# A change to a kernel

A Trainium2 kernel in Tile for eight cores. Each change is traced through the code before it is run; then its result is given, and at the end why.

## The inputs

From the reference program:

~~~python
D_MODEL = 4096
BATCH = 1
SEQ = 256
DEPTH = 1
D_MIX = D_MODEL
D_POOL = D_MIX // 4
D_ATTN = D_MIX // 2
D_SSM = D_MIX - D_POOL - D_ATTN
POOL_WINDOWS = (2, 4, 8, 16)
N_POOL_GROUPS = len(POOL_WINDOWS)
POOL_GROUP = D_POOL // N_POOL_GROUPS
HEAD_DIM = 128
N_HEADS = D_ATTN // HEAD_DIM
Q_BLOCK = 128
SSM_GROUP = 16
N_SSM_GROUPS = D_SSM // SSM_GROUP
SSM_STATE = 64
D_IN = 2 * D_POOL + 4 * D_ATTN + 2 * D_SSM
EPS = 1e-6
kernel_name = "hybrid_pool_stickbreak_s5_parallel"
_SPLIT_SIZES = (D_POOL, D_POOL, D_ATTN, D_ATTN, D_ATTN, D_ATTN, D_SSM, D_SSM)
_SPLIT_OFFSETS = tuple(int(v) for v in np.cumsum(_SPLIT_SIZES)[:-1])
_drawn_inputs = setup_float32
def setup_float32(seed: int = 0) -> dict:
    key = jax.random.key(0)
    ks = jax.random.split(key, 20)
    f32 = jnp.float32
    nrm = lambda k, shape, s: jax.random.normal(k, shape, f32) * s
    n_idx = jnp.arange(SSM_STATE, dtype=f32)
    return {
        "x": jax.random.normal(ks[0], (BATCH, SEQ, D_MODEL), f32),
        "ln_g": 1.0 + nrm(ks[1], (DEPTH, D_MODEL), 0.02),
        "w_in": nrm(ks[2], (DEPTH, D_MODEL, D_IN), D_MODEL ** -0.5),
        "w_pool": nrm(ks[3], (DEPTH, N_POOL_GROUPS, POOL_GROUP, POOL_GROUP), POOL_GROUP ** -0.5),
        "pool_scale": 1.0 + nrm(ks[4], (DEPTH, D_POOL), 0.1),
        "lam_re": -0.5 + nrm(ks[5], (DEPTH, N_SSM_GROUPS, SSM_STATE), 0.01),
        "lam_im": math.pi * n_idx + nrm(ks[6], (DEPTH, N_SSM_GROUPS, SSM_STATE), 0.01),
        "log_dt": jax.random.uniform(ks[7], (DEPTH, N_SSM_GROUPS), f32,
                                     math.log(1e-3), math.log(1e-1)),
        "b_re": nrm(ks[8], (DEPTH, N_SSM_GROUPS, SSM_STATE, SSM_GROUP), (2 * SSM_GROUP) ** -0.5),
        "b_im": nrm(ks[9], (DEPTH, N_SSM_GROUPS, SSM_STATE, SSM_GROUP), (2 * SSM_GROUP) ** -0.5),
        "c_re": nrm(ks[10], (DEPTH, N_SSM_GROUPS, SSM_GROUP, SSM_STATE), (2 * SSM_STATE) ** -0.5),
        "c_im": nrm(ks[11], (DEPTH, N_SSM_GROUPS, SSM_GROUP, SSM_STATE), (2 * SSM_STATE) ** -0.5),
        "d_skip": nrm(ks[12], (DEPTH, D_SSM), 1.0),
        "w_glu": nrm(ks[13], (DEPTH, D_SSM, 2 * D_SSM), D_SSM ** -0.5),
        "b_glu": nrm(ks[14], (DEPTH, 2 * D_SSM), 0.01),
        "branch_g": 1.0 + nrm(ks[15], (DEPTH, D_MIX), 0.02),
        "w_out": nrm(ks[16], (DEPTH, D_MIX, D_MODEL), (2 * DEPTH * D_MIX) ** -0.5),
        "final_g": 1.0 + nrm(ks[17], (D_MODEL,), 0.02),
    }
def setup_float32(seed=0):
    import zlib
    import numpy as np
    out = dict(_drawn_inputs(seed))
    spreads = {}
    factors = {'ln_g': 4.689,
     'pool_scale': 2.977,
     'lam_re': 64.0,
     'lam_im': 41.112,
     'log_dt': 41.944,
     'b_re': 57.328,
     'b_im': 57.784,
     'c_re': 58.176,
     'c_im': 58.624,
     'b_glu': 29.004,
     'branch_g': 20.529,
     'final_g': 8.168}
    for name, (base, spread) in spreads.items():
        noise = np.random.default_rng([zlib.crc32(name.encode()), seed]).standard_normal(out[name].shape)
        drawn = base * np.exp(spread * noise) if base else spread * noise
        out[name] = __import__('jax').numpy.asarray(drawn.astype(out[name].dtype))
    for name, factor in factors.items():
        out[name] = (out[name] * factor).astype(out[name].dtype)
    return out
def setup_inputs():
    return {k: jnp.asarray(v).astype(jnp.bfloat16) for k, v in setup_float32(0).items()}
~~~

## The kernel

This version passes the check below. Parts that the changes do not touch are left out, as marked.

~~~python
import numpy as np
import ml_dtypes
from contextlib import ExitStack
from concourse import bass, mybir, replica_groups
from concourse.libnrt import PhysicalAddress, get_dma_mask_from_physical
N_CORES = 8
EPS = 1e-6
ACT = mybir.ActivationFunctionType
ALU = mybir.AluOpType
AX = mybir.AxisListType
BF = mybir.dt.bfloat16
F32 = mybir.dt.float32
EN = mybir.EngineType
SHARD = ("core_a", "core_b", "hbm")
PAIRED = ("core_b", "hbm", "core_a")
def blk(c):
    return 2 * (c % 4) + c // 4
def input_shard_spec():
    return {
        "w_out": (None, None, SHARD),
        "pool_scale": (None, PAIRED),
        "d_skip": (None, PAIRED),
        "lam_re": (None, PAIRED, None),
        "lam_im": (None, PAIRED, None),
        "log_dt": (None, PAIRED),
        "b_re": (None, PAIRED, None, None),
        "b_im": (None, PAIRED, None, None),
        "c_re": (None, PAIRED, None, None),
        "c_im": (None, PAIRED, None, None),
        "w_pool": (None, ("core_b", "hbm"), None, "core_a"),
        "final_g": (SHARD,),
    }
def _consts():
    i = np.arange(128)
    strict = (i[:, None] < i[None, :]).astype(np.float32)
    ones = np.ones((128, 128), np.float32)
    mask = np.concatenate([strict, ones, strict], axis=1)
    negtri = -(i[:, None] >= i[None, :]).astype(np.float32)
    neginf = np.where(strict > 0, 0.0, -1e30).astype(np.float32)
    parity = np.stack([((i // 16) % 2 == 0), ((i // 16) % 2 == 1)], axis=1).astype(np.float32)
    pad = np.zeros((128, 6), np.float32)
    c = np.concatenate([mask, negtri, -ones, neginf, parity, pad], axis=1)
    band = np.zeros((4, 256, 256), np.float32)
    for g, w in enumerate((2, 4, 8, 16)):
        for l in range(256):
            lo = max(0, l - w + 1)
            band[g, lo : l + 1, l] = 1.0 / min(l + 1, w)
            band[g, l, l] -= 1.0
    return c.astype(ml_dtypes.bfloat16), band.astype(ml_dtypes.bfloat16)
class Peers:
    def __init__(self, arm):
        self.arm = arm
        self.rank = arm.logical % N_CORES
        self.base = arm.logical - self.rank
    def phys(self, rank):
        return replica_groups.logical_to_physical_core_id(self.base + rank, self.arm.node_id_4)
    def send(self, cc, rank, out, in_, sem):
        dst = self.phys(rank)
        pa = PhysicalAddress.from_phys(dst, node_id=self.arm.node_id_4)
        cc.remote_dma(out, in_, remote_sem=sem, pid=pa.pnc, routing_id=pa.rid,
                      dma_engine_mask=get_dma_mask_from_physical(self.arm.pa.phys, dst))
    def inc(self, src, dst):
        return bin(get_dma_mask_from_physical(self.phys(src), self.phys(dst))).count("1")
def kernel(tc, ins, outs):
    nc = tc.nc
    V, S, G, T, SP = nc.vector, nc.scalar, nc.gpsimd, nc.tensor, nc.sync
    cnp, bnp = _consts()
    const_d = nc.inline_tensor(cnp, name="consts")
    band_d = nc.inline_tensor(bnp, name="bands")
    eye_d = nc.inline_tensor(np.eye(128, dtype=np.float32), name="eye32")
    groups = [list(range(N_CORES))]
    x = ins["x"]
    w_in = ins["w_in"]
    with ExitStack() as es:
        pool = es.enter_context(tc.sbuf_pool(name="sb", bufs=1))
        psA = es.enter_context(tc.psum_pool(name="psA", bufs=3))
        psT = es.enter_context(tc.psum_pool(name="psT", bufs=2))
        psM = es.enter_context(tc.psum_pool(name="psM", bufs=3))
        es.enter_context(tc.manual_schedule(engines={EN.PE, EN.DVE, EN.Activation, EN.Pool}))
        def sb(shape, dt, name):
            return pool.tile(shape, dt, name=name, tag=name)
        def acc(name):
            return psA.tile([128, 512], F32, name=name, tag="acc")
        def misc(name):
            return psM.tile([128, 512], F32, name=name, tag="misc")
        def tps(name):
            return psT.tile([128, 1024], BF, name=name, tag="tp")
        def tpf(name):
            return psT.tile([128, 512], F32, name=name, tag="tp")
        m1 = sb([128, 512], BF, "m1")
        r1 = sb([128, 8, 512], BF, "r1")
        m2 = sb([128, 256 + 6], F32, "m2")
        r2 = sb([128, 8, 256 + 6], F32, "r2")
        m2b = m2[:, 0:256].bitcast(BF)
        r2b = r2[:].bitcast(BF)
        m3 = [sb([128, 256], BF, f"m3{h}") for h in range(2)]
        gsl = sb([128, 2, 256], BF, "gsl")
        gsw = sb([128, 2, 256], BF, "gsw")
        m4 = [sb([128, 258], F32, f"m4{t}") for t in range(2)]
        xn = pool.tile([128, 2, 4096], BF, name="xn", tag="xn")
        xv = x[0].rearrange("(t p) d -> p t d", p=128)
        def load_x(j):
            SP.dma_start(out=xn[:, :, j * 512:(j + 1) * 512], in_=xv[:, :, j * 512:(j + 1) * 512])
        load_x(0)
        lrows = sb([32, 128], BF, "lrows")
        S.dma_start(out=lrows[:], in_=ins["ln_g"][0].rearrange("(r c) -> r c", c=128))
        pid = SP.partition_id()
        pblk = (pid % 4) * 2 + pid // 4
        identt = sb([128, 128], BF, "identt")
        ident = identt[:]
        G.memset(ident, 0.0)
        G.affine_select(out=ident, in_=ident, pattern=[[-1, 128]], compare_op=ALU.not_equal, fill=1.0, base=0, channel_multiplier=1)
        rows = sb([10, 128], BF, "rows")
        G.dma_start(out=rows[0:4, :], in_=ins["lam_re"][0].rearrange("(j q) p -> j (q p)", q=2))
        G.dma_start(out=rows[4:8, :], in_=ins["lam_im"][0].rearrange("(j q) p -> j (q p)", q=2))
        ldt = sb([4, 2], BF, "ldt")
        G.dma_start(out=ldt[:], in_=ins["log_dt"][0].rearrange("(j q) -> j q", q=2))
        G.dma_start(out=rows[8:9, :], in_=ins["pool_scale"][:, :])
        G.dma_start(out=rows[9:10, :], in_=ins["d_skip"][:, :])
        tim = sb([128, 256], F32, "tim")
        G.iota(tim[:], [[1, 256]], base=0, channel_multiplier=0, allow_small_or_imprecise_dtypes=True)
        bld = [sb([128, 4, 16], BF, f"bld{i}") for i in range(2)]
        cld = [sb([128, 64], BF, f"cld{i}") for i in range(2)]
        for i, nm in enumerate(("b_re", "b_im")):
            G.dma_start(out=bld[i][:], in_=ins[nm][0].rearrange("(j q) p c -> (q p) j c", q=2))
        for i, nm in enumerate(("c_re", "c_im")):
            G.dma_start(out=cld[i][:], in_=ins[nm][0].rearrange("g c p -> (g c) p"))
        cst = sb([128, cnp.shape[1]], BF, "cst")
        G.dma_start(out=cst[:], in_=const_d[:, :])
        mask = cst[:, 0:384]
        negtri = cst[:, 384:512]
        negone = cst[:, 512:640]
        neginf = cst[:, 640:768]
        parity = cst[:, 768:770]
        eye32 = sb([128, 128], F32, "eye32")
        G.dma_start(out=eye32[:], in_=eye_d[:, :])
        bnat = [sb([128, 4, 2, 16], BF, f"bnat{i}") for i in range(2)]
        for i in range(2):
            G.memset(bnat[i][:], 0.0)
        paced = []
        def pace(inst, depth):
            if len(paced) >= depth:
                tc.add_manual_dep(inst.ins, paced[-depth].ins.name,
                                  mybir.DependencyInfo(mybir.DependencyClass.Sync, mybir.DependencyReason.DATA),
                                  reason="short DMA queues beside the exchanges")
            paced.append(inst)
        wt = {}
        wqk = pool.tile([128, 2, 32, 256], BF, name="wqk", tag="wqk")
        def load_w(name, first, width, chunk):
            t = wqk[:, "qk".index(name)] if name in ("q", "k") else (
                pool.tile([128, 32, 128], BF, name="w_" + name, tag="w128", bufs=2) if width == 128
                else pool.tile([128, 32, 256], BF, name="w_" + name, tag="w256", bufs=2))
            wt[name] = t
            def one(c):
                return SP.dma_start(
                    out=t[:, c * chunk:(c + 1) * chunk, :],
                    in_=w_in[0, c * chunk * 128:(c + 1) * chunk * 128, bass.ds(first, width)]
                    .rearrange("(t p) n -> p t n", p=128),
                )
            return one
        def load_all(name, first, width, ch, depth):
            ld = load_w(name, first, width, ch)
            for j in range(32 // ch):
                pace(ld(j), depth)
        lq = load_w("q", pid * 256 + 2048, 256, 4)
        lk = load_w("k", pid * 256 + 4096, 256, 4)
        for j in range(8):
            lq(j)
            lk(j)
            for i in ((1, 2) if j == 0 else (j + 2,)):
                if i < 8:
                    load_x(i)
# ... lines 173 to 175 left out
        rowsL = sb([6, 128], BF, "rowsL")
        SP.dma_start(out=rowsL[0:1, :], in_=ins["branch_g"][:, bass.ds(pblk * 128, 128)])
        SP.dma_start(out=rowsL[1:2, :], in_=ins["branch_g"][:, bass.ds(pblk * 128 + 3072, 128)])
        SP.dma_start(out=rowsL[2:4, :], in_=ins["branch_g"][0, bass.ds(pid * 256 + 1024, 256)].rearrange("(r c) -> r c", c=128))
        SP.dma_start(out=rowsL[4:5, :], in_=ins["b_glu"][:, bass.ds(pblk * 128, 128)])
        SP.dma_start(out=rowsL[5:6, :], in_=ins["b_glu"][:, bass.ds(pblk * 128 + 1024, 128)])
        band = sb([128, 2, 256], BF, "band")
        SP.dma_start(out=band[:], in_=band_d[bass.ds(pid % 4, 1), :, :].rearrange("o (t p) l -> p (o t) l", p=128))
        load_all("g", (pid // 4) * (11264 - 1024) + (pid % 4) * 256 + 1024, 256, 4, 4)
        wpool = sb([128, 2, 128], BF, "wpool")
        SP.dma_start(out=wpool[:], in_=ins["w_pool"][0, 0].rearrange("(t p) d -> p t d", p=128))
        wglu = sb([128, 8, 2, 128], BF, "wglu")
        for i in range(2):
            pace(SP.dma_start(out=wglu[:, :, i, :], in_=ins["w_glu"][0, :, bass.ds(pblk * 128 + 1024 * i, 128)].rearrange("(t p) n -> p t n", p=128)), 3)
        load_all("ag", pid * 256 + 8192, 256, 4, 3)
        fg = sb([128, 512], BF, "fg")
        wo = pool.tile([128, 32, 512], BF, name="wo", tag="wqk")
        wov = ins["w_out"][0].rearrange("(t p) n -> p t n", p=128)
        for a in (0, 2, 4, 6, 24, 26, 28, 30, 8, 10, 12, 14, 16, 18, 20, 22):
            pace(SP.dma_start(out=wo[:, a:a + 2, :], in_=wov[:, a:a + 2, :]), 3)
            if a == 30:
                SP.dma_start(out=fg[:], in_=ins["final_g"][:].partition_broadcast(128))
        junkA = sb([128, 512], BF, "junkA")
        junkV = sb([128, 512], BF, "junkV")
        warmt = sb([128, 256], BF, "warmt")
        warm = warmt[:]
        V.memset(warm, 0.0)
        epsh = sb([128, 8], F32, "epsh")
        V.memset(epsh[:], -0.5)
        onesf = sb([128, 128], F32, "onesf")
        V.memset(onesf[:], 1.0)
        halfpi = sb([128, 1], F32, "halfpi")
        V.memset(halfpi[:], float(np.float32(np.pi / 2)))
        ones1 = sb([128, 1], BF, "ones1")
        V.memset(ones1[:], 1.0)
        dpid = V.partition_id()
        wps = misc("warm")
        def warmup(n):
            for _ in range(n):
                T.matmul(wps[:, 0:256], warm[:, 0:128], warm, start=True, stop=True, skip_group_check=True)
        warmup(12)
        xT = sb([128, 32, 256], BF, "xT")
        ssx = sb([128, 2, 8], F32, "ssx")
        lng = sb([128, 32], F32, "lng")
        accQ = acc("accQ")
        accK = acc("accK")
        def transposes(j):
            halves = [tps(f"xt{j}"), misc(f"xs{j}")[:].bitcast(BF)]
            if j == 0:
                lps = misc("lps")[:, 0:32].bitcast(BF)
                T.transpose(lps[:, 0:32], lrows[:, :], ident[0:32, 0:32])
                V.tensor_copy(lng[:], lps[:, 0:32])
            for i in range(4):
                for t in range(2):
                    T.transpose(halves[i // 2][:, (i % 2 * 2 + t) * 128:(i % 2 * 2 + t + 1) * 128],
                                xn[:, t, (j * 4 + i) * 128:(j * 4 + i + 1) * 128], ident)
            for i in range(2):
                kt = j * 4 + i
                V.tensor_scalar(xT[:, kt, :], halves[0][:, i * 256:(i + 1) * 256], lng[:, kt:kt + 1], None, ALU.mult)
                S.activation(xT[:, kt + 2, :], halves[1][:, i * 256:(i + 1) * 256], ACT.Copy, scale=lng[:, kt + 2:kt + 3])
        def squares(j):
            S.activation(junkA[:], xn[:, 0, j * 512:(j + 1) * 512], ACT.Square, accum_out=ssx[:, 0, j:j + 1])
            V.scalar_tensor_tensor(junkV[:], xn[:, 1, j * 512:(j + 1) * 512], 1.0, xn[:, 1, j * 512:(j + 1) * 512],
                                   ALU.mult, ALU.mult, accum_out=ssx[:, 1, j:j + 1])
        def qk(j):
            for i in range(4):
                kt = j * 4 + i
                for a, nm in ((accQ, "q"), (accK, "k")):
                    for h in range(2):
                        T.matmul(a[:, h * 256:(h + 1) * 256], wt[nm][:, kt, h * 128:(h + 1) * 128], xT[:, kt, :],
                                 start=(kt == 0 and h == 0), stop=(kt == 31), skip_group_check=True)
# ... lines 247 to 252 left out
        def s4(n):
            return sb([128, 4], F32, "s4" + n)[:]
        hx, th, f, k1, em, er, den, cr, ci, s1, c1, sn, cs, t1, t2 = (
            s4(n) for n in ("hx", "th", "f", "k1", "em", "er", "den", "cr", "ci", "s1", "c1", "sn", "cs", "t1", "t2"))
        MAGIC = 12582912.0
        TWO_PI = 2 * np.pi
        C1 = 6.28125
        C2 = float(np.float32(TWO_PI - C1))
        PI_S = 3.1415925
        angk = pool.tile([128, 2, 4, 256], F32, name="angk", tag="r3")
# ... lines 263 to 267 left out
        def s5_inputs():
            for i in range(2):
                for q in range(2):
                    V.tensor_copy(bnat[i][q * 64:(q + 1) * 64, :, q, :], bld[i][q * 64:(q + 1) * 64, :, :])
                    V.tensor_scalar(cnat[i][:, q, :], cld[i][:], parity[:, q:q + 1], None, ALU.mult)
# ... lines 273 to 309 left out
        xres = sb([128, 2, 512], BF, "xres")
# ... lines 311 to 337 left out
        accU = acc("accU")
        def su(lo, hi):
            for kt in range(lo, hi):
                T.matmul(accU[:, 0:256], wt["su"][:, kt, :], xT[:, kt, :], start=(kt == 0), stop=(kt == 31))
# ... lines 342 to 357 left out
        BT = sb([128, 2, 128], BF, "BT")
        CT = sb([128, 2, 128], F32, "CT")
# ... lines 360 to 385 left out
        ssm = pool.tile([128, 16, 2, 256], BF, name="ssm", tag="xn")
        yps = misc("yps")
        states = {}
        def bu(j):
            bp = tpf(f"bu{j}")
            for i in range(2):
                T.matmul(bp[:, i * 256:(i + 1) * 256], BT[32 * j:32 * j + 32, i, :], uT[32 * j:32 * j + 32, :],
                         start=(i == 0), stop=True, skip_group_check=True)
            S.activation(ssm[:, j].rearrange("p i t -> p (i t)"), bp[:], ACT.Copy)
# ... lines 395 to 410 left out
        def yj(j):
            for i in range(2):
                T.matmul(yps[32 * j:32 * j + 32, 0:256], Cc[i][:, 32 * j:32 * j + 32], states[j][:, i, :],
                         start=(i == 0), stop=(i == 1), skip_group_check=True)
# ... lines 415 to 431 left out
        for h in range(2):
            T.matmul(sc[h][:, 0:256], kT[:, h, 0:128], qT[:, h, :], start=True, stop=False, skip_group_check=True)
            T.matmul(sc[h][:, 256:384], kT[:, h, 128:256], qT[:, h, 128:256], start=False, stop=False, skip_group_check=True)
            sp = sps[h]
            S.activation(sp[:], sc[h][:, 0:384], ACT.Softplus)
            G.tensor_tensor(sp[:], sp[:], mask, ALU.mult)
            G.tensor_copy(spm[h][:], sp[:])
            G.tensor_tensor(spl[h][:], sp[:], spm[h][:], ALU.subtract)
        v = sb([128, 2, 256], BF, "v")
        for t in range(2):
            S.activation(v[:, t, :], accV[:, t * 256:(t + 1) * 256], ACT.Copy, scale=rs[:, t:t + 1])
        accP = acc("accP")
        for kt in range(32):
            for t in range(2):
                T.matmul(accP[:, t * 128:(t + 1) * 128], xT[:, kt, t * 128:(t + 1) * 128], wt["px"][:, kt, :],
                         start=(kt == 0 and t == 0), stop=(kt == 31), skip_group_check=True)
            if kt == 9:
                yj(0)
# ... lines 450 to 452 left out
        for t in range(2):
            S.activation(px[:, t, :], accP[:, t * 128:(t + 1) * 128], ACT.Copy, scale=rs[:, t:t + 1])
        def proj_cm(a, name, h, lo, hi, first):
            for kt in range(lo, hi):
                T.matmul(a[:, h * 256:(h + 1) * 256], wt[name][:, kt, h * 128:(h + 1) * 128], xT[:, kt, :],
                         start=(kt == 0 and first), stop=(kt == 31), skip_group_check=True)
        r3 = pool.tile([128, 8, 2, 256], BF, name="r3", tag="r3")
        with tc.collective(replica_groups=groups, sems=5,
                           shared_outs=[r1[:], r2[:], r3[:], gsw[:]]) as cc:
            e1, e2, e3a, e3b, eg = cc.sems
            accG = acc("accG")
            proj_cm(accG, "g", 0, 0, 6, True)
            pps = tpf("pps")
            T.matmul(pps[:, 0:256], px[:, 0, :], band[:, 0, :], start=True, stop=False, skip_group_check=True)
            T.matmul(pps[:, 128:256], px[:, 1, :], band[:, 1, 128:256], start=False, stop=True, skip_group_check=True)
            S.activation(m1[:, 0:256], pps[:, 0:256], ACT.Copy)
            yj(2)
            proj_cm(accG, "g", 0, 6, 16, True)
            yj(3)
            ysum = sb([128, 256], F32, "ysum")
            V.scalar_tensor_tensor(ysum[:], uT[:], dskip, yps[:, 0:256], ALU.mult, ALU.add)
            S.activation(m1[:, 256:512], ysum[:], ACT.Gelu_apprx_tanh)
            n = cc.remote_dma_broadcast_einops(r1[:], m1[:], remote_sem=e1, repeat="R p f -> S p R f")
            cc.wait_inc(e1, n, acquire=[r1[:]])
            proj_cm(accG, "g", 0, 16, 24, True)
            wts = [sb([128, 384], BF, f"wts{h}") for h in range(2)]
            for h in range(2):
                for part in (spm[h], spl[h]):
                    T.matmul(sc[h][:, 0:256], negtri, part[:, 0:256], start=False, stop=False, skip_group_check=True)
                    T.matmul(sc[h][:, 128:256], negone, part[:, 256:384], start=False, stop=False, skip_group_check=True)
                    T.matmul(sc[h][:, 256:384], negtri, part[:, 256:384], start=False, stop=False, skip_group_check=True)
                T.matmul(sc[h][:, 0:128], ident, neginf, start=False, stop=False, skip_group_check=True)
                T.matmul(sc[h][:, 256:384], ident, neginf, start=False, stop=True, skip_group_check=True)
                S.activation(wts[h][:], sc[h][:, 0:384], ACT.Exp)
            proj_cm(accG, "g", 0, 24, 32, True)
            proj_cm(accG, "g", 1, 0, 10, False)
            vpl = misc("vpl")[:, 0:8].bitcast(BF)
            T.transpose(vpl[:, 0:6], rowsL[:, :], ident[0:6, 0:6])
            vecL = sb([128, 6], F32, "vecL")
            V.tensor_copy(vecL[:], vpl[:, 0:6])
# ... lines 493 to 495 left out
            hbg = sb([128, 1], F32, "hbg")
            V.tensor_scalar(hbg[:], bg, 0.5, None, ALU.mult)
            yaps = tpf("yaps")
            for h in range(2):
                T.matmul(yaps[:, h * 256:(h + 1) * 256], v[:, 0, h * 128:(h + 1) * 128], wts[h][:, 0:256],
                         start=(h == 0), stop=False, skip_group_check=True)
                T.matmul(yaps[:, h * 256 + 128:(h + 1) * 256], v[:, 1, h * 128:(h + 1) * 128], wts[h][:, 256:384],
                         start=False, stop=True, skip_group_check=True)
            proj_cm(accG, "g", 1, 10, 32, False)
            yat = sb([128, 2, 256], F32, "yat")
            V.tensor_copy(yat[:].rearrange("p h q -> p (h q)"), yaps[:])
            sqa = sb([128, 2, 256], BF, "sqa")
            S.activation(sqa[:], yat[:], ACT.Square)
            gl = sb([128, 2, 256], F32, "gl")
            V.tensor_tensor(gl[:], accG[:].rearrange("p (h t) -> p h t", h=2), rsb[:, None, :].to_broadcast([128, 2, 256]), ALU.mult)
            S.activation(gsl[:], gl[:], ACT.Silu)
            for arm in tc.SwitchCoreId([EN.Pool]):
                me = Peers(arm)
                r, branch = me.rank, me.rank // 4
                for h in range(2):
                    me.send(cc, r % 4 + 4 * h, gsw[:, branch, :], gsl[:, h, :], eg)
                cc.wait_inc(eg, me.inc(r % 4, r) + me.inc(r % 4 + 4, r), acquire=[gsw[:]])
            pg = sb([128, 2, 256], BF, "pg")
            for i in range(2):
                V.tensor_copy(pg[:, i, :], r1[:, bass.ds(dpid % 4 + 4 * i, 1), 0:256].rearrange("p o t -> p (o t)"))
            mps = misc("mps")
            for i in range(2):
                T.matmul(mps[:, 0:256], wpool[:, i, :], pg[:, i, :], start=(i == 0), stop=(i == 1))
            ypl = sb([128, 256], F32, "ypl")
            V.tensor_scalar(ypl[:], mps[:, 0:256], pscale, None, ALU.mult)
            sqp = sb([128, 256], BF, "sqp")
            S.activation(sqp[:], ypl[:], ACT.Square)
            gps = misc("gps")
            for i in (1, 0):
                for r in range(8):
                    T.matmul(gps[:, i * 256:(i + 1) * 256], wglu[:, blk(r), i, :], r1[:, r, 256:512],
                             start=(r == 0 and i == 1), stop=(r == 7), skip_group_check=True)
            sgt = sb([128, 256], F32, "sgt")
            S.activation(sgt[:], gps[:, 256:512], ACT.Tanh, scale=0.5, bias=hbg[:])
            V.tensor_scalar(sgt[:], sgt[:], 0.5, 0.5, ALU.mult, ALU.add)
            yss = sb([128, 256], F32, "yss")
            V.scalar_tensor_tensor(yss[:], gps[:, 0:256], bv, sgt[:], ALU.add, ALU.mult)
            sqs = sb([128, 256], BF, "sqs")
            S.activation(sqs[:], yss[:], ACT.Square)
            V.scalar_tensor_tensor(m2b[:, 0:256], ypl[:], g_pool, gsw[:, 0, :], ALU.mult, ALU.mult)
            V.scalar_tensor_tensor(m2b[:, 256:512], yss[:], g_ssm, gsw[:, 1, :], ALU.mult, ALU.mult)
            accA = [acc(f"accA{h}") for h in range(2)]
            def agate(h, lo, hi):
                for kt in range(lo, hi):
                    T.matmul(accA[h][:, 0:256], wt["ag"][:, kt, h * 128:(h + 1) * 128], xT[:, kt, :], start=(kt == 0), stop=(kt == 31))
            def agate_out(h):
                gla = pool.tile([128, 256], F32, name=f"gla{h}", tag="gla", bufs=2)
                V.tensor_tensor(gla[:], accA[h][:, 0:256], rsb[:], ALU.mult)
                sla = pool.tile([128, 256], F32, name=f"sla{h}", tag="sla", bufs=2)
                S.activation(sla[:], gla[:], ACT.Silu)
                V.scalar_tensor_tensor(m3[h][:], yat[:, h, :], g_attn[h], sla[:], ALU.mult, ALU.mult)
                e3 = (e3a, e3b)[h]
                n = cc.remote_dma_broadcast_einops(r3[:, :, h, :], m3[h][:], remote_sem=e3, repeat="R p f -> S p R f")
                cc.wait_inc(e3, n, acquire=[r3[:, :, h, :]])
            agate(0, 0, 16)
            ssp = misc("ssp")
            for t in range(2):
                tsl = slice(t * 128, (t + 1) * 128)
                T.matmul(ssp[:, t * 3:t * 3 + 1], sqp[:, tsl], ones1[:], start=(t == 0), stop=True, skip_group_check=True)
                T.matmul(ssp[:, t * 3 + 1:t * 3 + 2], sqs[:, tsl], ones1[:], start=False, stop=True, skip_group_check=True)
                for h in range(2):
                    T.matmul(ssp[:, t * 3 + 2:t * 3 + 3], sqa[:, h, tsl], ones1[:], start=False, stop=(h == 1), skip_group_check=True)
            V.tensor_copy(m2[:, 256:262], ssp[:, 0:6])
            n = cc.remote_dma_broadcast_einops(r2[:], m2[:], remote_sem=e2, repeat="R p f -> S p R f")
            cc.wait_inc(e2, n, acquire=[r2[:]])
            r4w = pool.tile([128, 2, 8, 258], F32, name="r4w", tag="w256", bufs=2)
            G.memset(r4w[:], 0.0)
            V.memset(m4[0][:, 257:258], 0.0)
            agate(0, 16, 32)
            agate_out(0)
            sst = sb([128, 6], F32, "sst")
            V.tensor_reduce(sst[:], r2[:, :, 256:262].rearrange("p r c -> p c r"), AX.X, ALU.add)
            scl = sb([128, 2, 3], F32, "scl")
            sstv = sst[:].rearrange("p (t b) -> p t b", t=2)
            V.tensor_scalar(scl[:, :, 0:2], sstv[:, :, 0:2], 1.0 / 1024, EPS, ALU.mult, ALU.add)
            V.tensor_scalar(scl[:, :, 2:3], sstv[:, :, 2:3], 1.0 / 2048, EPS, ALU.mult, ALU.add)
            bsc = sb([128, 6], F32, "bsc")
            agate(1, 0, 32)
            G.tensor_tensor(bsc[:], scl[:].rearrange("p t b -> p (t b)"), epsh[:, 0:6], ALU.pow)
            agate_out(1)
        r4 = [r4w[:, t] for t in range(2)]
        r4b = [r.bitcast(BF) for r in r4]
        fin2 = pool.tile([128, 2, 8, 512], BF, name="fin2", tag="xn")
        o = [sb([128, 512], F32, f"o{t}") for t in range(2)]
        with tc.collective(replica_groups=groups, sems=2, shared_outs=[r4w[:]]) as ce:
            def proj(bank, src, cols=slice(0, 512)):
                for i, (l, kt) in enumerate(src):
                    T.matmul(bank[:, cols], l, wo[:, kt, cols], start=(i == 0), stop=(i == len(src) - 1), skip_group_check=True)
            def attn(t):
                return [(r3[:, r, h, t * 128:(t + 1) * 128], 8 + 2 * r + h) for h in range(2) for r in range(8)]
            def pooled(t):
                return [(r2b[:, r, t * 128:(t + 1) * 128], blk(r)) for r in range(8)]
            def ssmed(t):
                return [(r2b[:, r, 256 + t * 128:256 + (t + 1) * 128], 24 + blk(r)) for r in range(8)]
            def add(t, bank, b, prev, cols=slice(0, 512)):
                V.scalar_tensor_tensor(o[t][:, cols], bank[:, cols], bsc[:, t * 3 + b:t * 3 + b + 1], prev, ALU.mult, ALU.add)
            def message(t, cols, ss):
                S.activation(junkA[:, cols], o[t][:, cols], ACT.Square, accum_out=ss)
                V.tensor_tensor(m4[t][:, cols.start // 2:cols.stop // 2].bitcast(BF), o[t][:, cols], fg[:, cols], ALU.mult)
            def send(t, words, sent):
                for arm in tc.SwitchCoreId([EN.Pool]):
                    me = Peers(arm)
                    me.send(ce, 0, r4w[:, t, me.rank, words], m4[t][:, words], ce.sems[t])
                    if words.stop == 258 and me.rank == 0:
                        ce.wait_inc(ce.sems[t], sum(me.inc(r, 0) for r in range(N_CORES)) * sent, acquire=[r4[t]])
            def store(t):
                fs = sb([128, 1], F32, f"fs{t}")
                V.tensor_reduce(fs[:], r4[t][:, :, 256:258], AX.XY, ALU.add)
                V.tensor_scalar(fs[:], fs[:], 1.0 / 4096, EPS, ALU.mult, ALU.add)
                rst = sb([128, 1], F32, f"rst{t}")
                G.tensor_tensor(rst[:], fs[:], epsh[:, 0:1], ALU.pow)
                for b, on_act in ((0, False), (2, True), (4, False), (6, False)):
                    fin, src = fin2[:, t, b:b + 2], r4b[t][:, b:b + 2, 0:512]
                    if on_act:
                        S.activation(fin, src, ACT.Copy, scale=rst[:])
                    else:
                        V.tensor_scalar(fin, src, rst[:], None, ALU.mult)
                    SP.dma_start(out=outs[0][0, t * 128:(t + 1) * 128, b * 512:(b + 2) * 512], in_=fin.rearrange("p r c -> p (r c)"))
            op = [acc("op0"), acc("op1")]
            os_ = [misc("os0"), misc("os1")]
            oa0 = misc("oa0")
            proj(op[0], pooled(0))
            add(0, op[0], 0, xres[:, 0, :])
            proj(os_[0], ssmed(0))
            add(0, os_[0], 1, o[0][:])
            proj(op[1], pooled(1))
            add(1, op[1], 0, xres[:, 1, :])
            proj(oa0, attn(0))
            add(0, oa0, 2, o[0][:])
            message(0, slice(0, 512), m4[0][:, 256:257])
            send(0, slice(0, 258), 1)
            proj(os_[1], ssmed(1))
            add(1, os_[1], 1, o[1][:])
            ssq = sb([128, 2], F32, "ssq")
            oa1 = [acc("oa1a"), tpf("oa1b"), tpf("oa1c")]
            for i, (lo, hi) in enumerate(((0, 256), (256, 384), (384, 512))):
                cols = slice(lo, hi)
                proj(oa1[i], attn(1), cols)
                add(1, oa1[i], 2, o[1][:, cols], cols)
                message(1, cols, ssq[:, i:i + 1] if i < 2 else m4[1][:, 256:257])
                if i == 1:
                    V.tensor_tensor(m4[1][:, 257:258], ssq[:, 0:1], ssq[:, 1:2], ALU.add)
                send(1, slice(lo // 2, hi // 2 if i < 2 else 258), 3)
            store(0)
            store(1)
~~~

## The check

Each version is built for the chip and then run in the instruction-level simulator with its race detector on. The run must end, and the outputs must be finite and agree with the reference within bounds. A version can fail by a data race, a semaphore race, a deadlock, NaN or inf, wrong values, a read of memory that it has not written, or a refusal by the build. The simulator fills memory that was never written with NaN and refuses most reads of bytes that still belong to an earlier tile. Tile gives a tile its slot at its first write; tiles of one tag take their slots in the order in which the code first writes them, while other ready work may be reordered; a deadlock over slots is found when the kernel is built.

## Change 1, to the kernel above

~~~diff
--- before.py
+++ after.py
@@ -32,21 +32,14 @@
     }
 def _consts():
     i = np.arange(128)
-    strict = (i[:, None] < i[None, :]).astype(np.float32)
-    ones = np.ones((128, 128), np.float32)
-    mask = np.concatenate([strict, ones, strict], axis=1)
-    negtri = -(i[:, None] >= i[None, :]).astype(np.float32)
-    neginf = np.where(strict > 0, 0.0, -1e30).astype(np.float32)
     parity = np.stack([((i // 16) % 2 == 0), ((i // 16) % 2 == 1)], axis=1).astype(np.float32)
-    pad = np.zeros((128, 6), np.float32)
-    c = np.concatenate([mask, negtri, -ones, neginf, parity, pad], axis=1)
     band = np.zeros((4, 256, 256), np.float32)
     for g, w in enumerate((2, 4, 8, 16)):
         for l in range(256):
             lo = max(0, l - w + 1)
             band[g, lo : l + 1, l] = 1.0 / min(l + 1, w)
             band[g, l, l] -= 1.0
-    return c.astype(ml_dtypes.bfloat16), band.astype(ml_dtypes.bfloat16)
+    return parity.astype(ml_dtypes.bfloat16), band.astype(ml_dtypes.bfloat16)
 class Peers:
     def __init__(self, arm):
         self.arm = arm
@@ -67,7 +60,6 @@
     cnp, bnp = _consts()
     const_d = nc.inline_tensor(cnp, name="consts")
     band_d = nc.inline_tensor(bnp, name="bands")
-    eye_d = nc.inline_tensor(np.eye(128, dtype=np.float32), name="eye32")
     groups = [list(range(N_CORES))]
     x = ins["x"]
     w_in = ins["w_in"]
@@ -87,8 +79,10 @@
             return psT.tile([128, 1024], BF, name=name, tag="tp")
         def tpf(name):
             return psT.tile([128, 512], F32, name=name, tag="tp")
-        m1 = sb([128, 512], BF, "m1")
-        r1 = sb([128, 8, 512], BF, "r1")
+        m1 = sb([128, 256], BF, "m1")
+        pl = sb([128, 256], BF, "pl")
+        psw = sb([128, 2, 256], BF, "psw")
+        r1 = sb([128, 8, 256], BF, "r1")
         m2 = sb([128, 256 + 6], F32, "m2")
         r2 = sb([128, 8, 256 + 6], F32, "r2")
         m2b = m2[:, 0:256].bitcast(BF)
@@ -96,7 +90,7 @@
         m3 = [sb([128, 256], BF, f"m3{h}") for h in range(2)]
         gsl = sb([128, 2, 256], BF, "gsl")
         gsw = sb([128, 2, 256], BF, "gsw")
-        m4 = [sb([128, 258], F32, f"m4{t}") for t in range(2)]
+        m4 = [sb([128, 2, 129], F32, f"m4{t}") for t in range(2)]
         xn = pool.tile([128, 2, 4096], BF, name="xn", tag="xn")
         xv = x[0].rearrange("(t p) d -> p t d", p=128)
         def load_x(j):
@@ -125,18 +119,27 @@
             G.dma_start(out=bld[i][:], in_=ins[nm][0].rearrange("(j q) p c -> (q p) j c", q=2))
         for i, nm in enumerate(("c_re", "c_im")):
             G.dma_start(out=cld[i][:], in_=ins[nm][0].rearrange("g c p -> (g c) p"))
-        cst = sb([128, cnp.shape[1]], BF, "cst")
-        G.dma_start(out=cst[:], in_=const_d[:, :])
+        parity = sb([128, 2], BF, "parity")
+        G.dma_start(out=parity[:], in_=const_d[:, :])
+        cst = sb([128, 768], BF, "cst")
         mask = cst[:, 0:384]
         negtri = cst[:, 384:512]
         negone = cst[:, 512:640]
         neginf = cst[:, 640:768]
-        parity = cst[:, 768:770]
         eye32 = sb([128, 128], F32, "eye32")
-        G.dma_start(out=eye32[:], in_=eye_d[:, :])
+        G.tensor_copy(eye32[:], ident)
+        def triangle(out, inside, fill, op):
+            G.memset(out, inside)
+            G.affine_select(out=out, in_=out, pattern=[[1, 128]], compare_op=op, fill=fill, base=0, channel_multiplier=-1)
         bnat = [sb([128, 4, 2, 16], BF, f"bnat{i}") for i in range(2)]
         for i in range(2):
             G.memset(bnat[i][:], 0.0)
+        triangle(mask[:, 0:128], 1.0, 0.0, ALU.is_gt)
+        G.memset(mask[:, 128:256], 1.0)
+        G.tensor_copy(mask[:, 256:384], mask[:, 0:128])
+        triangle(negtri, -1.0, 0.0, ALU.is_le)
+        G.memset(negone, -1.0)
+        triangle(neginf, 0.0, -1e30, ALU.is_gt)
         paced = []
         def pace(inst, depth):
             if len(paced) >= depth:
@@ -202,6 +205,8 @@
         V.memset(warm, 0.0)
         epsh = sb([128, 8], F32, "epsh")
         V.memset(epsh[:], -0.5)
+        epsn = sb([128, 16], F32, "epsn")
+        V.memset(epsn[:], EPS / 16)
         onesf = sb([128, 128], F32, "onesf")
         V.memset(onesf[:], 1.0)
         halfpi = sb([128, 1], F32, "halfpi")
@@ -457,21 +462,27 @@
                 T.matmul(a[:, h * 256:(h + 1) * 256], wt[name][:, kt, h * 128:(h + 1) * 128], xT[:, kt, :],
                          start=(kt == 0 and first), stop=(kt == 31), skip_group_check=True)
         r3 = pool.tile([128, 8, 2, 256], BF, name="r3", tag="r3")
-        with tc.collective(replica_groups=groups, sems=5,
-                           shared_outs=[r1[:], r2[:], r3[:], gsw[:]]) as cc:
-            e1, e2, e3a, e3b, eg = cc.sems
+        with tc.collective(replica_groups=groups, sems=6,
+                           shared_outs=[r1[:], r2[:], r3[:], gsw[:], psw[:]]) as cc:
+            e1, e2, e3a, e3b, eg, ep = cc.sems
             accG = acc("accG")
             proj_cm(accG, "g", 0, 0, 6, True)
             pps = tpf("pps")
             T.matmul(pps[:, 0:256], px[:, 0, :], band[:, 0, :], start=True, stop=False, skip_group_check=True)
             T.matmul(pps[:, 128:256], px[:, 1, :], band[:, 1, 128:256], start=False, stop=True, skip_group_check=True)
-            S.activation(m1[:, 0:256], pps[:, 0:256], ACT.Copy)
+            S.activation(pl[:], pps[:, 0:256], ACT.Copy)
+            for arm in tc.SwitchCoreId([EN.Pool]):
+                me = Peers(arm)
+                r = me.rank
+                for peer in (r % 4, r % 4 + 4):
+                    me.send(cc, peer, psw[:, r // 4, :], pl[:], ep)
+                cc.wait_inc(ep, me.inc(r % 4, r) + me.inc(r % 4 + 4, r), acquire=[psw[:]])
             yj(2)
             proj_cm(accG, "g", 0, 6, 16, True)
             yj(3)
             ysum = sb([128, 256], F32, "ysum")
             V.scalar_tensor_tensor(ysum[:], uT[:], dskip, yps[:, 0:256], ALU.mult, ALU.add)
-            S.activation(m1[:, 256:512], ysum[:], ACT.Gelu_apprx_tanh)
+            S.activation(m1[:], ysum[:], ACT.Gelu_apprx_tanh)
             n = cc.remote_dma_broadcast_einops(r1[:], m1[:], remote_sem=e1, repeat="R p f -> S p R f")
             cc.wait_inc(e1, n, acquire=[r1[:]])
             proj_cm(accG, "g", 0, 16, 24, True)
@@ -515,12 +526,9 @@
                 for h in range(2):
                     me.send(cc, r % 4 + 4 * h, gsw[:, branch, :], gsl[:, h, :], eg)
                 cc.wait_inc(eg, me.inc(r % 4, r) + me.inc(r % 4 + 4, r), acquire=[gsw[:]])
-            pg = sb([128, 2, 256], BF, "pg")
-            for i in range(2):
-                V.tensor_copy(pg[:, i, :], r1[:, bass.ds(dpid % 4 + 4 * i, 1), 0:256].rearrange("p o t -> p (o t)"))
             mps = misc("mps")
             for i in range(2):
-                T.matmul(mps[:, 0:256], wpool[:, i, :], pg[:, i, :], start=(i == 0), stop=(i == 1))
+                T.matmul(mps[:, 0:256], wpool[:, i, :], psw[:, i, :], start=(i == 0), stop=(i == 1))
             ypl = sb([128, 256], F32, "ypl")
             V.tensor_scalar(ypl[:], mps[:, 0:256], pscale, None, ALU.mult)
             sqp = sb([128, 256], BF, "sqp")
@@ -528,7 +536,7 @@
             gps = misc("gps")
             for i in (1, 0):
                 for r in range(8):
-                    T.matmul(gps[:, i * 256:(i + 1) * 256], wglu[:, blk(r), i, :], r1[:, r, 256:512],
+                    T.matmul(gps[:, i * 256:(i + 1) * 256], wglu[:, blk(r), i, :], r1[:, r, :],
                              start=(r == 0 and i == 1), stop=(r == 7), skip_group_check=True)
             sgt = sb([128, 256], F32, "sgt")
             S.activation(sgt[:], gps[:, 256:512], ACT.Tanh, scale=0.5, bias=hbg[:])
@@ -563,9 +571,8 @@
             V.tensor_copy(m2[:, 256:262], ssp[:, 0:6])
             n = cc.remote_dma_broadcast_einops(r2[:], m2[:], remote_sem=e2, repeat="R p f -> S p R f")
             cc.wait_inc(e2, n, acquire=[r2[:]])
-            r4w = pool.tile([128, 2, 8, 258], F32, name="r4w", tag="w256", bufs=2)
+            r4w = pool.tile([128, 2, 8, 2, 129], F32, name="r4w", tag="w256", bufs=2)
             G.memset(r4w[:], 0.0)
-            V.memset(m4[0][:, 257:258], 0.0)
             agate(0, 16, 32)
             agate_out(0)
             sst = sb([128, 6], F32, "sst")
@@ -582,64 +589,65 @@
         r4b = [r.bitcast(BF) for r in r4]
         fin2 = pool.tile([128, 2, 8, 512], BF, name="fin2", tag="xn")
         o = [sb([128, 512], F32, f"o{t}") for t in range(2)]
+        H = [slice(0, 256), slice(256, 512)]
         with tc.collective(replica_groups=groups, sems=2, shared_outs=[r4w[:]]) as ce:
             def proj(bank, src, cols=slice(0, 512)):
                 for i, (l, kt) in enumerate(src):
                     T.matmul(bank[:, cols], l, wo[:, kt, cols], start=(i == 0), stop=(i == len(src) - 1), skip_group_check=True)
             def attn(t):
-                return [(r3[:, r, h, t * 128:(t + 1) * 128], 8 + 2 * r + h) for h in range(2) for r in range(8)]
+                return [(r3[:, r, h, t * 128:(t + 1) * 128], 8 + 2 * r + h) for r in range(8) for h in range(2)]
             def pooled(t):
                 return [(r2b[:, r, t * 128:(t + 1) * 128], blk(r)) for r in range(8)]
             def ssmed(t):
                 return [(r2b[:, r, 256 + t * 128:256 + (t + 1) * 128], 24 + blk(r)) for r in range(8)]
             def add(t, bank, b, prev, cols=slice(0, 512)):
                 V.scalar_tensor_tensor(o[t][:, cols], bank[:, cols], bsc[:, t * 3 + b:t * 3 + b + 1], prev, ALU.mult, ALU.add)
-            def message(t, cols, ss):
-                S.activation(junkA[:, cols], o[t][:, cols], ACT.Square, accum_out=ss)
-                V.tensor_tensor(m4[t][:, cols.start // 2:cols.stop // 2].bitcast(BF), o[t][:, cols], fg[:, cols], ALU.mult)
-            def send(t, words, sent):
+            def half_out(t, h, bank):
+                add(t, bank, 2, o[t][:, H[h]], H[h])
+                S.activation(junkA[:, H[h]], o[t][:, H[h]], ACT.Square, accum_out=m4[t][:, h, 128:129])
+                V.tensor_tensor(m4[t][:, h, 0:128].bitcast(BF), o[t][:, H[h]], fg[:, H[h]], ALU.mult)
                 for arm in tc.SwitchCoreId([EN.Pool]):
                     me = Peers(arm)
-                    me.send(ce, 0, r4w[:, t, me.rank, words], m4[t][:, words], ce.sems[t])
-                    if words.stop == 258 and me.rank == 0:
-                        ce.wait_inc(ce.sems[t], sum(me.inc(r, 0) for r in range(N_CORES)) * sent, acquire=[r4[t]])
-            def store(t):
+                    me.send(ce, 0, r4w[:, t, me.rank, h, :], m4[t][:, h, :], ce.sems[t])
+                    if h == 1 and me.rank == 0:
+                        ce.wait_inc(ce.sems[t], sum(me.inc(r, 0) for r in range(N_CORES)) * 2, acquire=[r4[t]])
+            rst = [sb([128, 1], F32, f"rst{t}") for t in range(2)]
+            def final_scale(t):
                 fs = sb([128, 1], F32, f"fs{t}")
-                V.tensor_reduce(fs[:], r4[t][:, :, 256:258], AX.XY, ALU.add)
-                V.tensor_scalar(fs[:], fs[:], 1.0 / 4096, EPS, ALU.mult, ALU.add)
-                rst = sb([128, 1], F32, f"rst{t}")
-                G.tensor_tensor(rst[:], fs[:], epsh[:, 0:1], ALU.pow)
-                for b, on_act in ((0, False), (2, True), (4, False), (6, False)):
-                    fin, src = fin2[:, t, b:b + 2], r4b[t][:, b:b + 2, 0:512]
-                    if on_act:
-                        S.activation(fin, src, ACT.Copy, scale=rst[:])
-                    else:
-                        V.tensor_scalar(fin, src, rst[:], None, ALU.mult)
-                    SP.dma_start(out=outs[0][0, t * 128:(t + 1) * 128, b * 512:(b + 2) * 512], in_=fin.rearrange("p r c -> p (r c)"))
+                fsj = sb([128, 8, 2], F32, f"fsj{t}")
+                V.scalar_tensor_tensor(fsj[:], r4[t][:, :, :, 128:129].rearrange("p r h o -> p r (h o)"), 1.0 / 4096,
+                                       epsn[:].rearrange("p (r h) -> p r h", h=2), ALU.mult, ALU.add, accum_out=fs[:])
+                G.tensor_tensor(rst[t][:], fs[:], epsh[:, 0:1], ALU.pow)
+            def store(t, b, on_act):
+                fin, src = fin2[:, t, b:b + 2].rearrange("p r (h c) -> p r h c", h=2), r4b[t][:, b:b + 2, :, 0:256]
+                if on_act:
+                    S.activation(fin, src, ACT.Copy, scale=rst[t][:])
+                else:
+                    V.tensor_scalar(fin, src, rst[t][:], None, ALU.mult)
+                SP.dma_start(out=outs[0][0, t * 128:(t + 1) * 128, b * 512:(b + 2) * 512], in_=fin2[:, t, b:b + 2].rearrange("p r c -> p (r c)"))
             op = [acc("op0"), acc("op1")]
             os_ = [misc("os0"), misc("os1")]
-            oa0 = misc("oa0")
-            proj(op[0], pooled(0))
-            add(0, op[0], 0, xres[:, 0, :])
-            proj(os_[0], ssmed(0))
-            add(0, os_[0], 1, o[0][:])
-            proj(op[1], pooled(1))
-            add(1, op[1], 0, xres[:, 1, :])
-            proj(oa0, attn(0))
-            add(0, oa0, 2, o[0][:])
-            message(0, slice(0, 512), m4[0][:, 256:257])
-            send(0, slice(0, 258), 1)
-            proj(os_[1], ssmed(1))
-            add(1, os_[1], 1, o[1][:])
-            ssq = sb([128, 2], F32, "ssq")
-            oa1 = [acc("oa1a"), tpf("oa1b"), tpf("oa1c")]
-            for i, (lo, hi) in enumerate(((0, 256), (256, 384), (384, 512))):
-                cols = slice(lo, hi)
-                proj(oa1[i], attn(1), cols)
-                add(1, oa1[i], 2, o[1][:, cols], cols)
-                message(1, cols, ssq[:, i:i + 1] if i < 2 else m4[1][:, 256:257])
-                if i == 1:
-                    V.tensor_tensor(m4[1][:, 257:258], ssq[:, 0:1], ssq[:, 1:2], ALU.add)
-                send(1, slice(lo // 2, hi // 2 if i < 2 else 258), 3)
-            store(0)
-            store(1)
+            for t in range(2):
+                proj(op[t], pooled(t))
+                add(t, op[t], 0, xres[:, t, :])
+            for t in range(2):
+                proj(os_[t], ssmed(t))
+                add(t, os_[t], 1, o[t][:])
+            oa = [[acc("oa0a"), misc("oa0b")], [tpf("oa1a"), tpf("oa1b")]]
+            for h in range(2):
+                proj(oa[0][h], attn(0), H[h])
+                half_out(0, h, oa[0][h])
+            proj(oa[1][0], attn(1), H[0])
+            half_out(1, 0, oa[1][0])
+            final_scale(0)
+            store(0, 0, False)
+            proj(oa[1][1], attn(1), H[1])
+            half_out(1, 1, oa[1][1])
+            store(0, 2, True)
+            store(0, 4, False)
+            store(0, 6, False)
+            final_scale(1)
+            store(1, 0, False)
+            store(1, 2, True)
+            store(1, 4, False)
+            store(1, 6, False)
~~~

### Trace

1. The diff, hunk by hunk.
   - `_consts` keeps only `parity` [128,2] and the bands. `eye_d` goes.
   - `m1` and `r1` halve to 256 columns. `pl` [128,256] and `psw` [128,2,256] are new. `m4[t]` becomes [128,2,129].
   - `parity` is its own tile. `cst` [128,768] is filled by Pool, and `eye32` by a Pool copy.
   - `epsn` [128,16] is new.
   - The collective has `sems=6` and `psw[:]`. An exchange on `ep` is added, and `m1` holds only the gelu.
   - `pg` goes; matmuls read `psw[:, i, :]` and `r1[:, r, :]`.
   - `r4w` becomes [128,2,8,2,129]; the memset of `m4[0]` column 257 goes.
   - The tail sends two halves per row tile, reorders `attn`, spreads the PSUM tags, computes `fs` in one instruction and interleaves the stores.

2. Are the built constants the old ones? With `pattern=[[1, 128]]` and `channel_multiplier=-1` the tested value is j − p. `ident` confirms the sense: it keeps where the compare holds and fills elsewhere. The `is_gt` mask keeps 1.0 for p < j, which is `strict`. The `is_le` case keeps −1.0 for p ≥ j, which is `negtri`. `neginf` keeps 0 for p < j and fills −1e30 elsewhere. Columns 128:256 of `mask` are ones, 256:384 copy 0:128, and `negone` is −1. For p=0, j=0 the values are 0, −1, −1e30, as before. Every column 0:768 is covered.

3. Could a Pool core read another core's unfinished bytes there? The Trainium skill (GPSIMD Engine Reference) says consecutive Pool instructions do not hold the eight cores to each other, and the danger is a read of another core's partitions. Each copy and select here reads and writes the same partitions, so each core meets its own bytes. `eye32` reads `ident` after its select. Readers on other engines receive Tile's dependencies on the new writers. `parity[:, q:q+1]` slices a tile where it sliced an AP, and a DMA of all 128×2 values fills it.

4. Does `psw` hold what `pg` held? The old slot i was the pooled part of rank `dpid % 4 + 4 * i`. Now rank r sends `pl[:]` to ranks r%4 and r%4+4, into slot r//4. Receiver 6 receives rank 2 in slot 0 and rank 6 in slot 1; the old reads were ranks 2 and 6. Receiver 0 receives 0 and 4; receiver 7 receives 3 and 7. Same contents, both slots written.

5. Semaphore `ep`: the wait is `me.inc(r % 4, r) + me.inc(r % 4 + 4, r)`, the popcounts of the masks of precisely the two sends that target r. No other transfer uses `ep`, and there is one wait. `acquire=[psw[:]]` orders the later matmul after it. `pl` and `psw` are each written once, so no later writer meets a transfer in flight.

6. Can the new Pool wait block? Every core issues both sends before waiting. The sends need `pl`, hence `pps` and `px`, earlier in the code. Parts of the scan are left out (lines 395 to 410); they precede this point in program order. No core's send to `ep` depends on a peer passing its own `ep` wait, so no cycle arises.

7. `m1[:]` is wholly written by the Gelu, and the broadcast fills `r1[:, R, :]`. `gps` reads `r1[:, r, :]`, the former columns 256:512. The removed bulk in `r1` (4096 bytes), `m1` and `pg` exceeds the additions, so space shrinks.

8. `m4` without its memset: is every sent word written? For h=0 and h=1, words 0:128 come from the `tensor_tensor` through `.bitcast(BF)` (256 values), and word 128 from `accum_out`. That is all 129 words. The send of h=0 reads words 0:129 of the row while h=1 writes words 129:258, so they are disjoint.

9. Destination and counts: `r4w[:, t, me.rank, h, :]` is 516 bytes at offset 516·h within a rank's 1032. Each rank sends twice on `ce.sems[t]`; rank 0 waits for the sum of `me.inc(r, 0)` times 2. Tiles 0 and 1 have separate semaphores, so no increment of one can meet the other's wait. Ranks 1 to 7 read the zeros of `G.memset(r4w[:])`; its four free dimensions 2, 8, 2, 129 are contiguous.

10. `final_scale`: the input view takes word 128 of each half, shape [128,8,2], steps 258 and 129. The merge `(h o)` has o of size 1, so it is a single step of 129. The output is the sum of ss/4096 + EPS/16 over 16 elements, mean + EPS. `accum_out` sums as in `squares`, and `fsj` is not read. On ranks 1 to 7 `fs` is EPS, and its power −0.5 is finite.

11. Does the interleaving hang core 0? Pool runs send(0,0), send(0,1) with its wait, send(1,0), pow for rst0, send(1,1) with its wait, pow for rst1. The first wait needs every rank's tile 0 sends, which need nothing from `ce` on core 0 beyond entry. DVE runs half_out(1,0), final_scale(0), store(0,0), then half_out(1,1). store(0,0) needs the pow after send(1,0), which needs half_out(1,0), already ahead on DVE. send(1,1) follows. The other ranks have no such wait. No circle.

12. Is `r4[0]` read while remote writes proceed? Its two sends per rank have all been counted by the acquire; later writes land in `r4[1]`, other bytes.

13. PSUM slots: acc takes op0, op1, oa0a (3); misc takes os0, os1, oa0b (3); tp takes oa1a, oa1b (2). Every tag fits without reuse inside the tail, and earlier tiles' readers precede. Each `proj` starts with `start=(i == 0)` in its own bank; `half_out` reads only H[h], the columns written. The first PE write and DVE read are ordered by dependency, and no two groups share a bank.

14. `attn` now runs h innermost: (r=0,h=0)→kt 8, (0,1)→9, (3,1)→15, (7,1)→23. Same 16 pairs, other summation order. Both `r3` halves were acquired in `cc`.

15. Stores: `fin` is [128,2,2,256], and `src` is `r4b[t][:, b:b+2, :, 0:256]` with steps 516, 258, 1. The bf16 offset of word 129 is 516 bytes, element aligned. b = 0, 2, 4, 6 covers all eight ranks for both t, and each DMA reads a fully written pair.

16. Weighing: nothing found fails on any schedule. The riskiest new access is the PE read of `psw[:, i, :]`, filled only by sends. It is closed by `cc.wait_inc(ep, ...)` with `acquire=[psw[:]]`. Residual doubt lies in builder acceptance of the `is_le` select and the size-1 merge, where the Trainium skill does not say. The forecast is a pass.

Verdict before the run: it passes the check (chance of passing: 86 in 100).

### Result

The version was refused by the build.

~~~text
AssertionError: affine_select: compare_op=is_le must be one of is_gt, is_ge, is_equal, not_equal, the comparisons TENSOR_SCALAR_AFFINE_SELECT encodes (neuron-cc: NCC_IXCG808 "Unimplemented ALU opcode"); for < / <= negate base, channel_multiplier and the pattern steps and use is_gt / is_ge
~~~

## Trying a fix

The build rejects `compare_op=is_le` in `affine_select`; it accepts only `is_gt`, `is_ge`, `is_equal` and `not_equal`. The added helper `triangle` hands its `op` straight to that argument, and only `triangle(negtri, -1.0, 0.0, ALU.is_le)` brings the refused one. Step 2 derived its values and step 16 left its acceptance in doubt. The tested value is j - p, so this call meant -1 where j - p <= 0 and 0 elsewhere. A repair that keeps the select has to supply the same matrix with an accepted comparison. `is_gt` selects exactly the complement, so exchanging the two values suffices: memset 0.0, keep it where j - p > 0, fill -1.0 elsewhere. This leaves the shared helper and its two other calls, already `is_gt`, unchanged; the select for `ident` uses `not_equal`.

~~~diff
--- before.py
+++ after.py
@@ -138,5 +138,5 @@
         G.memset(mask[:, 128:256], 1.0)
         G.tensor_copy(mask[:, 256:384], mask[:, 0:128])
-        triangle(negtri, -1.0, 0.0, ALU.is_le)
+        triangle(negtri, 0.0, -1.0, ALU.is_gt)
         G.memset(negone, -1.0)
         triangle(neginf, 0.0, -1e30, ALU.is_gt)
~~~

At p = j the tested value is 0, `is_gt` fails and -1.0 is filled; p < j keeps 0.0, so `negtri` equals the old constant. Every select then uses an accepted comparison. No count or space total changes. The refusal came early in the build, so later lines are still untried: the five-dimensional `G.memset(r4w[:])`, the merge `(h o)`, and the new `ep` exchange. Those appear sound, and a pass is likely. Chance of passing: 85 in 100.

The patched version passed the check.

The run confirms the patched version in the simulator's check; it was not run on a chip. The patch cures the fault for the check: the build accepts `is_gt`, and `negtri` keeps its values. It adds no order and gives up no part of the change. The other printed `affine_select` calls need no mending. The pass covers `G.memset(r4w[:])`, the merge `(h o)` and the `ep` exchange only together with the rest.

## Why change 1 failed

The rule is about what the instruction can encode, and the error text is its source: a select whose comparison lies outside the encoded set is refused, however right its arithmetic.

Before the change nothing tested these lines against it. `negtri` came from numpy through the constant DMA, and the only printed `affine_select` used `ALU.not_equal`.

On a chip. The build refuses this version, so no program exists and nothing reaches a chip.

The trace in hindsight. Step 2 went wrong by omission. It wrote "The `is_le` case keeps −1.0 for p ≥ j, which is `negtri`", which is true of the values, and did not ask whether the operator is legal. The only evidence in the kernel was `compare_op=ALU.not_equal` for `ident`, which shows that one operator works and nothing of the others. Step 16 did name "builder acceptance of the `is_le` select" as a doubt and still forecast a pass at 86 in 100. The printed code could have shown that neither `is_gt` nor `is_le` stood in a printed `affine_select` before the change, but not which of them it encodes; the message supplies that list.

Step 7 gives bytes for `r1` alone, but its conclusion, the shrink, holds; per partition 4096 + 512 + 1024 bytes go, and `pl` 512, `psw` 1024, `epsn` 64 and small tiles come. Step 16's other doubt, the size-1 merge, stands in the patched version unchanged, and the build accepts it.

Steps 6 and 11 also rest on a false picture: they treat `cc.wait_inc` and `ce.wait_inc` as waits that Pool carries out between its sends. As called here, without `block_collective=True`, such a call only declares the count and holds no engine; this core's later accesses to the buffers in `acquire=` wait, here the matmuls that read `psw` and the reads of `r4[t]` in `final_scale` and `store`. Their conclusion that nothing hangs does not need a Pool wait.

To carry over. When a change calls `affine_select` with a comparison the kernel had not used, check the operator itself besides the triangle it yields: only `is_gt`, `is_ge`, `is_equal` and `not_equal` are encoded, and a less-than form must be written either with base, pattern steps and multiplier negated, or, where the kept values are all one constant as after the memset here, as the complementary comparison with the kept and filled values exchanged.
